# Transformer layer: two FFNs, two attention kinds, gated per-layer embedding

A Trainium2 kernel in raw Bass, and a series of changes to it. Each change is traced through the code, then its result is given.

The kernel runs one layer over 256 tokens of width 2048, so `T` is 2, `KC` is 16, and `KS` and `XU` are 8. SP streams weights through a ring of four `raw` slots; ACT rounds each slot into `w_high`, DVE forms the remainder in `w_rest`, and PE multiplies both parts into the bank pairs `acc[0]` (banks 0 and 1) and `acc[1]` (banks 2 and 3). PE transposes activations and the norm gains in `gain_in` through the `turn` banks 4 to 7 (the first gain goes through bank 2); ACT and DVE copy them out, the normed activations scaled by columns of `gain_T`. Buffers are reused: `h_high` starts at `turns_from`, where other tensors also lie, and `gain_in` is a piece of `branch`. Counting semaphores such as `turned`, `turn_high`, `turn_rest`, `w_used`, `w_rest_done`, `gain_turned` and `gain_T_ready` order the engines.

## The inputs

The reference program's inputs, by name, type and shape:

~~~text
x: float32 [1, 256, 2048]
p: float32 [1, 1, 256, 256]
g_ffn1_pre: float32 [1, 2048]
w_ffn1_gate: float32 [1, 2048, 5632]
w_ffn1_up: float32 [1, 2048, 5632]
w_ffn1_down: float32 [1, 5632, 2048]
g_ffn1_post: float32 [1, 2048]
g_mix_pre: float32 [1, 2048]
w_qkv: float32 [1, 2048, 4352]
b_qkv: float32 [1, 4352]
attn_sinks: float32 [1, 2, 8]
g_out_a: float32 [1, 1024]
g_out_b: float32 [1, 1024]
w_o: float32 [1, 2048, 2048]
b_o: float32 [1, 2048]
g_mix_post: float32 [1, 2048]
g_ffn2_pre: float32 [1, 2048]
w_ffn2_gate: float32 [1, 2048, 5632]
w_ffn2_up: float32 [1, 2048, 5632]
w_ffn2_down: float32 [1, 5632, 2048]
g_ffn2_post: float32 [1, 2048]
g_ple_pre: float32 [1, 2048]
w_ple_gate: float32 [1, 2048, 2048]
w_ple_proj: float32 [1, 256, 2048]
g_ple_post: float32 [1, 2048]
~~~

## The kernel

This version passes the check below. Parts that the changes do not touch are left out, as marked.

~~~python
from contextlib import ExitStack
import concourse.bass as bass
from concourse import mybir
F32 = mybir.dt.float32
F32R = mybir.dt.float32r
BF16 = mybir.dt.bfloat16
I32 = mybir.dt.int32
ALU = mybir.AluOpType
ACT = mybir.ActivationFunctionType
AX = mybir.AxisListType
P = 128
NB = 512
RING = 4
CPS = 2
EPS = 1e-6
HD = 64
WARM_1, WARM_2 = 6, 6
BIG = 1e30
VW = HD + 2
def layer_program(nc, x, p, g_ffn1_pre, w_ffn1_gate, w_ffn1_up, w_ffn1_down, g_ffn1_post,
                  g_mix_pre, w_qkv, b_qkv, attn_sinks, g_out_a, g_out_b, w_o, b_o, g_mix_post,
                  g_ffn2_pre, w_ffn2_gate, w_ffn2_up, w_ffn2_down, g_ffn2_post,
                  g_ple_pre, w_ple_gate, w_ple_proj, g_ple_post, out):
    _, S, D = x.shape
    F = w_ffn1_gate.shape[2]
    QKV = w_qkv.shape[2]
    PLE = p.shape[3]
    AW = g_out_a.shape[1]
    AH = AW // HD
    BH = attn_sinks.shape[1] * attn_sinks.shape[2]
    KVH = attn_sinks.shape[1]
    H = AH + BH
    T = S // P
    KC = D // P
    FC = F // P
    NBD = D // NB
    FB = F // NB
    CB = NB // P
    KS, FS = KC // CPS, FC // CPS
    QB, TAIL = QKV // NB, QKV % NB
    PC = PLE // P
# ... lines 42 to 46 left out
    S_QKV = S_DOWN1 + NBD * FS
    S_WO = S_QKV + (QB + 1) * KS
    S_FFN2 = S_WO + NBD * KS
    S_DOWN2 = S_FFN2 + 2 * KS * FB
    S_PROJ = S_DOWN2 + NBD * FS
    S_GATE = S_PROJ + NBD
    S_END = S_GATE + NBD * KS
    QH = 3 * AW
    KB = QH + BH * HD
    VB = KB + KVH * HD
    ZK, ZQ, ZKB = AW, 2 * AW, 2 * AW + BH * HD
    ZW = ZKB + KVH * HD
    QKV_BLOCKS = [(QH, NB), (KB, TAIL), (QH + NB, NB)] + [(part * AW + half * NB, NB)
                                                          for half in range(AW // NB) for part in range(3)]
    assert len(QKV_BLOCKS) == QB + 1 and sum(w for _, w in QKV_BLOCKS) == QKV
    B_QKV = 2 * FB + NBD
    B_WO = B_QKV + QB + 1
    B_FFN2 = B_WO + NBD
    B_PROJ = B_FFN2 + 2 * FB + NBD
    B_GATE = B_PROJ + NBD
    BPB = CB // CPS
    XU = KC // CPS
    U_X1 = 0
    U_H1 = U_X1 + XU
    U_MIX = U_H1 + BPB * FB
    U_O = U_MIX + XU
    U_X2 = U_O + XU
    U_H2 = U_X2 + XU
    U_P = U_H2 + BPB * FB
    U_PLE = U_P + 1
    UW = NB // BPB
    O_UNITS = list(range(XU // 2, XU)) + list(range(XU // 2))
    X_UNITS = list(range(XU))
    J_IN1, J_POST1, J_MIX, J_OB, J_OA, J_POSTM, J_IN2, J_POST2, J_PLE, J_POSTP = range(10)
    NJOB = 10
    OBLK = AW // NB
    squares = [T * (OBLK if j in (J_OA, J_OB) else NBD) for j in range(NJOB)]
    Q = [sum(squares[:j]) for j in range(NJOB + 1)]
    R_MIX, R_O, R_X2, R_PLE, R_OUT = (XU * k for k in range(5))
    CREDIT = 2
    PAIRS_B, PAIRS = BH // 2, H // 2
    NSLOT = (QB + 1) * KS
    L_KEYS = 2 * KS
    L_HEAD = L_KEYS + 2
    L_COUNT = L_KEYS + 4 * 5 + 3
    G_TAIL = (NSLOT - L_HEAD) // 2
    G_VALS = BH + AH // 2
    assert L_HEAD + 2 * (G_TAIL - 1) + 1 == NSLOT - 1 and G_TAIL - G_VALS < 4
    def slot_width(n):
        return TAIL if isinstance(n, int) and S_QKV + KS <= n < S_QKV + 2 * KS else NB
    def rows(w):
        return w[0].rearrange("(c p) n -> p c n", p=P)
    with ExitStack() as ctx:
        where = [(nc.sbuf_base + 127) // 128 * 128]
        def sb(name, shape, dt=F32):
            size = 4 if dt != BF16 else 2
            for d in shape[1:]:
                size *= d
            t = nc.alloc_sbuf_tensor_at(name, shape, dt, offset=where[0])
            where[0] += (size + 31) // 32 * 32
            return t
        def sem(name):
            return ctx.enter_context(nc.semaphore(name))
        raw = sb("raw", [P, RING, CPS, NB])
        w_high = sb("w_high", [P, RING, CPS, NB], F32R)
        w_rest = sb("w_rest", [P, RING, CPS, NB], F32R)
        x_high = sb("x_high", [P, KC, S], F32R)
        x_rest = sb("x_rest", [P, KC, S], F32R)
        resid = sb("resid", [P, T, D])
        branch = sb("branch", [P, T, D])
        silu_g = branch[:, 0, 0:T * NB].rearrange("p (t n) -> p t n", t=T)
        hidden = branch[:, 1, 0:T * NB].rearrange("p (t n) -> p t n", t=T)
        gain_row = sb("gain_row", [P, 2, NB])
        ident = sb("ident", [P, P])
        NG = 5
        G_FFN1, G_MIX, G_O, G_FFN2, G_PLE = (KC * k for k in range(NG))
        gain_in = branch[0:(NG - 1) * KC, 0, T * NB:T * NB + P]
        gain_T = sb("gain_T", [P, NG * KC])
        junk = sb("junk", [P, 2, NB], BF16)
        stat = sb("stat", [P, NJOB, T, NBD])
        ssum = sb("ssum", [P, NJOB, T])
        msq = sb("msq", [P, NJOB, T])
        rstd = sb("rstd", [P, NJOB, T])
        minus_half = sb("minus_half", [P, T])
        sinks = sb("sinks", [P, BH])
        spare = sb("spare", [P, 4])
        turns_from = where[0]
        h_high = sb("h_high", [P, FC, S], F32R)
        h_rest = sb("h_rest", [P, FC, S], F32R)
# ... lines 136 to 153 left out
        PTR = 4
        prob_T = sb("prob_T", [P, PTR, 3 * P])
        peak = sb("peak", [P, 2, T])
        neg_peak = sb("neg_peak", [P, 2, T])
        neg_sinks = sb("neg_sinks", [P, BH])
        sink_e = sb("sink_e", [P, BH, T])
        denom = sb("denom", [P, 2 * T])
        assert where[0] <= turns_to
        where[0] = turns_from
        p_sb = sb("p_sb", [P, T, PLE])
        assert where[0] <= turns_from + CPS * S * 4
        p_high = sb("p_high", [P, PC, S], F32R)
        p_rest = sb("p_rest", [P, PC, S], F32R)
        emb = sb("emb", [P, T, D])
        ple_row = sb("ple_row", [P, D])
        sig = sb("sig", [P, T, NB])
        gated = sb("gated", [P, T, NB])
        assert where[0] <= turns_to
        where[0] = turns_from
        gain1_in = sb("gain1_in", [KC, P])
        bank = [ctx.enter_context(nc.psum_tensor(f"bank{i}", [P, NB], F32)) for i in range(8)]
        acc = [bank[0:2], bank[2:4]]
        turn = bank[4:8]
        w_landed = [sem(f"w_landed{k}") for k in range(RING)]
        w_high_done, w_rest_done, w_used = sem("w_high_done"), sem("w_rest_done"), sem("w_used")
        x_landed = [sem(f"x_landed{k}") for k in range(XU)]
        gain1_landed, gains_landed = sem("gain1_landed"), sem("gains_landed")
        sinks_landed, p_landed = sem("sinks_landed"), sem("p_landed")
        row_landed = [sem("row_landed0"), sem("row_landed1")]
        bias_landed, mix_rows_landed = sem("bias_landed"), sem("mix_rows_landed")
        ple_row_landed, out_landed = sem("ple_row_landed"), sem("out_landed")
        pool_step, dve_step = sem("pool_step"), sem("dve_step")
        ident_ready, dist_ready = sem("ident_ready"), sem("dist_ready")
        gain_turned, gain_T_ready = sem("gain_turned"), sem("gain_T_ready")
        resid_ready = sem("resid_ready")
        turned = sem("turned")
        turn_high = sem("turn_high")
        turn_rest = sem("turn_rest")
        silu_ready, hidden_ready = sem("silu_ready"), sem("hidden_ready")
        squared, summed, rstd_ready = sem("squared"), sem("summed"), sem("rstd_ready")
# ... lines 194 to 202 left out
        def wait_prob_T(eng, h):
            if h < BH:
                eng.wait_ge(prob_T_b, h + 1)
            else:
                eng.wait_ge(prob_T_a, h - BH + 1)
        pair_bank, o_bank = bank[6], bank[7]
        def score_bank(g):
            return bank[0] if g > G_TAIL and (g - G_TAIL) % 2 else bank[4]
        def prob_bank(g):
            return bank[1] if g > G_TAIL and (g - G_TAIL) % 2 else bank[5]
        def blocks_for_pair(pr):
            if pr < PAIRS_B:
                return 2 if pr < PAIRS_B // 2 else 3
            return 5 if pr < (PAIRS_B + PAIRS) // 2 else 8
        def blocks_for_values(h):
            if h < BH:
                return 2
            return 6 if h < G_VALS else 9
        block = ctx.enter_context(nc.Block())
        @block.sync
        def _(sp):
            def load(n, k, src):
                if not (isinstance(n, int) and n < RING):
                    sp.wait_ge(w_rest_done, n - (RING - 1))
                sp.dma_start(raw[:, k, :, 0:src.shape[2]], src).then_inc(w_landed[k], 16)
            def load_block(n, w, slots, col, k0=0, s0=0, width=NB):
                v = rows(w)
                for s in range(s0, slots):
                    load(n + s, (k0 + s) % RING, v[:, CPS * s:CPS * s + CPS, bass.ds(col, width)])
            def ffn(n0, wg, wu, s0=0):
                load_block(n0, wg, KS, 0, s0=s0)
                load_block(n0 + KS, wu, KS, 0)
                with sp.Fori(1, FB) as i:
                    load_block(n0 + 2 * KS * i, wg, KS, NB * i)
                    load_block(n0 + KS + 2 * KS * i, wu, KS, NB * i)
            def down(n0, w, gain, blocks):
                with sp.Fori(0, NBD // 2) as j:
                    for h in range(2):
                        sp.wait_ge(branch_ready, CREDIT - 1 + blocks + 2 * j + h)
                        sp.dma_start(gain_row[:, h, :], gain[:, bass.ds(2 * NB * j + NB * h, NB)].to_broadcast([P, NB])
                                     ).then_inc(row_landed[h], 16)
                        load_block(n0 + FS * h + 2 * FS * j, w, FS, 2 * NB * j + NB * h, k0=FS * h)
            xv = x[0].rearrange("(t p) d -> p t d", p=P)
            for k in range(XU):
                sp.dma_start(resid[:, :, k * UW:(k + 1) * UW],
                             xv[:, :, k * UW:(k + 1) * UW]).then_inc(x_landed[k], 16)
                if k < RING or k % 2:
                    s = k if k < RING else RING + (k - RING) // 2
# ... lines 251 to 253 left out
            for i, (col, width) in enumerate(QKV_BLOCKS):
                if i == 0:
                    load_block(S_QKV, w_qkv, RING, col)
                    sp.wait_ge(w_used, S_QKV)
                    sp.dma_start(bias_row[:], b_qkv[:, :].to_broadcast([P, QKV])).then_inc(bias_landed, 16)
                load_block(S_QKV + KS * i, w_qkv, KS, col, s0=0 if i else RING, width=width)
            for nb in range(NBD):
                for s in range(KS):
                    if nb == 0 and s == RING:
                        sp.wait_ge(z_ready, QB + 1)
                        sp.dma_start(bias_row[:, 0:D], b_o[:, :].to_broadcast([P, D])).then_inc(mix_rows_landed, 16)
                        sp.dma_start(bias_row[:, D:2 * D], g_mix_post[:, :].to_broadcast([P, D])
                                     ).then_inc(mix_rows_landed, 16)
# ... lines 267 to 286 left out
            def step(ins):
                steps[0] += 1
                ins.then_inc(pool_step, 1)
                pool.wait_ge(pool_step, steps[0])
# ... lines 291 to 294 left out
            def factor(job):
                by = 4.0 if job in (J_POST1, J_POST2) else 1.0
                width = AW if job in (J_OA, J_OB) else D
                pool.wait_ge(summed, job + 1)
                step(nc.gpsimd.tensor_scalar(msq[:, job, :], ssum[:, job, :], by / width, by * EPS,
                                             ALU.mult, ALU.add))
                nc.gpsimd.tensor_tensor(rstd[:, job, :], msq[:, job, :], minus_half[:], ALU.pow
                                        ).then_inc(rstd_ready, 1)
# ... lines 303 to 316 left out
        def _(pe):
            def use_slot(n, k, high, rest, chunk, pair, first, last, width=NB):
                pe.wait_ge(w_rest_done, n + 1)
                for c in range(CPS):
                    for t in range(T):
# ... lines 322 to 325 left out
                        nc.tensor.matmul(o, xh, w_rest[:, k, c, 0:width], start=False, stop=False)
                        ins = nc.tensor.matmul(o, xr, w_high[:, k, c, 0:width], start=False,
                                               stop=last and c == CPS - 1)
                ins.then_inc(w_used, 1)
            def turn_chunks(src, b):
                for c in range(CPS):
                    for t in range(T):
                        ins = nc.tensor.transpose(b[:, (c * T + t) * P:(c * T + t + 1) * P], src(t, c), ident[:])
                ins.then_inc(turned, 1)
            def turn_unit(src, u0, k, unit, sem_, need):
                pe.wait_ge(sem_, need)
                free = u0 + max(0, k - len(turn) + 1)
                if free:
                    pe.wait_ge(turn_rest, free)
                turn_chunks(lambda t, c: src(t, CPS * unit + c), turn[k % len(turn)])
            def lead_block(n0, b, u0, turn_k, units=X_UNITS, turned_before=0, width=NB):
                for k in range(turned_before, 2):
                    turn_k(k)
                for s in range(KS):
                    pe.wait_ge(turn_rest, u0 + s + 1)
                    use_slot(n0 + s, s % RING, x_high, x_rest, CPS * units[s], acc[b % 2], s == 0, s == KS - 1, width)
                    if s + 2 < KS and s + 2 >= turned_before:
                        turn_k(s + 2)
            def x_block(n0, b, units=X_UNITS, width=NB):
                for s in range(KS):
                    use_slot(n0 + s, s % RING, x_high, x_rest, CPS * units[s], acc[b % 2], s == 0, s == KS - 1, width)
            def resid_chunk(t, c):
                return resid[:, t, c * P:(c + 1) * P]
            def o_chunk(t, c):
                at = c * P if c < AW // P else ZQ + c * P - AW
                return z[:, t, at:at + P]
            def warm_up(times):
                for _ in range(times):
                    nc.tensor.matmul(bank[3][:, 0:P], ident[:], ident[:], start=True, stop=True)
            def turn_x(k):
                turn_unit(resid_chunk, U_X1, k, k, x_landed[k], 16)
                if k == 0:
                    pe.wait_ge(gain1_landed, 16)
                    nc.tensor.transpose(bank[2][:, 0:KC], gain1_in[:], ident[0:KC, 0:KC]).then_inc(gain_turned, 1)
                if k < 2:
                    warm_up(WARM_2)
            def turn_gains():
                pe.wait_ge(gains_landed, 16 * NG)
                pe.wait_ge(turn_rest, U_X1 + XU)
                n = (NG - 1) * KC
                nc.tensor.transpose(turn[3][:, 0:n], gain_in, ident[0:n, 0:n]).then_inc(gain_turned, 1)
            def ffn(n0, b0, u_x, u_h, f):
                even, odd = acc[b0 % 2], acc[(b0 + 1) % 2]
                def turn_hidden(i):
                    pe.wait_ge(hidden_ready, f * FB + i)
                    pe.wait_ge(turn_rest, u_h - BPB + BPB * i)
                    for j in range(BPB):
                        turn_chunks(lambda t, c: hidden[:, t, (CPS * j + c) * P:(CPS * j + c + 1) * P], turn[j])
                if f:
                    pe.wait_ge(biased, T * (NBD - 1))
                    lead_block(n0, b0, u_x, lambda k: turn_unit(resid_chunk, u_x, k, k, resid_ready, R_X2 + k + 1))
                    pe.wait_ge(biased, T * NBD)
                else:
                    lead_block(n0, b0, u_x, turn_x)
                    pe.wait_ge(gain_T_ready, 1)
                x_block(n0 + KS, b0 + 1)
                if not f:
                    turn_gains()
                with pe.Fori(1, FB) as i:
                    n = n0 + 2 * KS * i
                    pe.wait_ge(silu_ready, f * FB + i)
                    for s in range(KS):
                        use_slot(n + s, s % RING, x_high, x_rest, CPS * s, even, s == 0, s == KS - 1)
                        if s == 1:
                            turn_hidden(i)
                    pe.wait_ge(hidden_ready, f * FB + i)
                    for s in range(KS):
                        use_slot(n + KS + s, s % RING, x_high, x_rest, CPS * s, odd, s == 0, s == KS - 1)
                turn_hidden(FB)
            def down(n0, b0, u_h, f):
                pe.wait_ge(silu_ready, f * FB + FB)
                with pe.Fori(0, NBD // 2) as j:
                    for h in range(2):
                        pe.wait_ge(branch_ready, CREDIT - 1 + 2 * NBD * f + 2 * j + h)
                        for s in range(FS):
                            pe.wait_ge(turn_rest, u_h + s + 1)
                            use_slot(n0 + FS * h + s + 2 * FS * j, (FS * h + s) % RING, h_high, h_rest, CPS * s,
                                     acc[(b0 + h) % 2], s == 0, s == FS - 1)
            pe.wait_ge(ident_ready, 1)
            warm_up(WARM_1)
            ffn(S_FFN1, 0, U_X1, U_H1, 0)
            down(S_DOWN1, 2 * FB, U_H1, 0)
            def turn_shared_keys():
                pe.wait_ge(z_ready, 2)
                pe.wait_ge(swap_ready, 2 * T)
                pe.wait_ge(turn_rest, U_MIX + XU)
                for t in range(T):
                    nc.tensor.transpose(pair_bank[:, t * P:(t + 1) * P], z[:, t, ZKB:ZKB + P], ident[:])
                for t in range(T):
                    ins = nc.tensor.transpose(pair_bank[:, S + t * P:S + (t + 1) * P], k_swap[:, t, :], ident[:])
                ins.then_inc(pair_turned, 1)
            def turn_pair(pr):
                pe.wait_ge(z_ready, blocks_for_pair(pr))
                pe.wait_ge(pair_T_ready, pr + 1)
                if pr == 6:
                    pe.wait_ge(count_T_ready, 1)
                at = ZQ + pr * P if pr < PAIRS_B else (pr - PAIRS_B) * P
                for t in range(T):
                    ins = nc.tensor.transpose(pair_bank[:, t * P:(t + 1) * P], z[:, t, at:at + P], ident[:])
                if pr >= PAIRS_B:
                    for t in range(T):
# ... lines 432 to 434 left out
            def turn_count():
                pe.wait_ge(count_ready, 1)
                pe.wait_ge(pair_T_ready, 7)
                for c in range(3):
                    ins = nc.tensor.transpose(pair_bank[:, c * P:(c + 1) * P], count[:, c * P:(c + 1) * P], ident[:])
                ins.then_inc(count_turned, 1)
            def scores(g):
# ... lines 442 to 448 left out
                q = qk_T[lo:lo + HD, (g // 2) % 2, 0, :]
                if g < BH:
                    k = kb_T[lo:lo + HD, (g // (BH // KVH) + g) % 2, :]
                else:
                    k = qk_T[lo:lo + HD, (g // 2) % 2, 1, :]
                b = score_bank(g)
                nc.tensor.matmul(b[:, 0:S], q[:, P:S], k, start=True, stop=True)
                nc.tensor.matmul(b[:, S:S + P], q[:, 0:P], k[:, 0:P], start=True, stop=True).then_inc(scored, 1)
            def turn_prob(h):
                pe.wait_ge(prob_ready, h + 1)
# ... lines 459 to 463 left out
                for c in range(3):
                    ins = nc.tensor.transpose(prob_bank(h)[:, c * P:(c + 1) * P],
                                              prob[:, h % 2, c * P:(c + 1) * P], ident[:])
                ins.then_inc(prob_turned, 1)
            def weigh(h):
                wait_prob_T(pe, h)
                pe.wait_ge(z_ready, blocks_for_values(h))
                pe.wait_ge(ones_ready, 1)
                if h % 2 == 0 and h:
                    pe.wait_ge(o_ready, h // 2)
                v = AH + h // (BH // KVH) if h < BH else h - BH
                w = prob_T[:, h % PTR, :]
                o = [o_bank[:, (h % 2 * T + t) * VW:(h % 2 * T + t + 1) * VW] for t in range(T)]
                nc.tensor.matmul(o[1], w[:, 0:P], vals[:, 0, v, :], start=True, stop=False)
                nc.tensor.matmul(o[1], w[:, P:2 * P], vals[:, 1, v, :], start=False, stop=True)
                nc.tensor.matmul(o[0], w[:, 2 * P:3 * P], vals[:, 0, v, :], start=True, stop=True
                                 ).then_inc(weighed, 1)
            def turn_mix(k):
                turn_unit(resid_chunk, U_MIX, k, k, resid_ready, R_MIX + k + 1)
            turn_mix(0)
            turn_mix(1)
            for L in range(NSLOT):
                i, s = divmod(L, KS)
                if i == 0:
                    pe.wait_ge(turn_rest, U_MIX + s + 1)
                if i >= 2 and s == 0:
                    pe.wait_ge(z_ready, i - 1)
                use_slot(S_QKV + L, s % RING, x_high, x_rest, CPS * s, acc[(B_QKV + i) % 2], s == 0, s == KS - 1,
                         QKV_BLOCKS[i][1])
                if L + 2 < XU:
                    turn_mix(L + 2)
                g = (L - L_HEAD) // 2
# ... lines 496 to 516 left out
            def turn_o(k):
                turn_unit(o_chunk, U_O, k, O_UNITS[k], resid_ready, R_O + k + 1)
# ... lines 519 to 526 left out
            def turn_ple(k):
                turn_unit(resid_chunk, U_PLE, k, k, resid_ready, R_PLE + k + 1)
            pe.wait_ge(p_landed, 16)
            pe.wait_ge(turn_rest, U_P)
            turn_chunks(lambda t, c: p_sb[:, t, c * P:(c + 1) * P], turn[len(turn) - 1])
            pe.wait_ge(turn_rest, U_PLE)
            for nb in range(NBD):
                if nb < 2:
# ... lines 535 to 549 left out
        def _(act):
            def high(n, k):
                if isinstance(n, int) and n >= S_END:
                    return
                act.wait_ge(w_landed[k], 4 * n - 4 * k + 16)
                if not (isinstance(n, int) and n < RING):
                    act.wait_ge(w_used, n - (RING - 1))
                width = slot_width(n)
                nc.scalar.copy(w_high[:, k, :, 0:width], raw[:, k, :, 0:width]).then_inc(w_high_done, 1)
            def ahead(n, s0, count_, k0=0):
                for s in range(s0, s0 + count_):
                    high(n + s + RING, (k0 + s) % RING)
            def square(q, src, job, t, b):
                if not (isinstance(q, int) and q < 2):
                    act.wait_ge(squared, q - 1)
                nc.scalar.activation(junk[:, t % 2, :], src, ACT.Square, accum_out=stat[:, job, t, b]
                                     ).then_inc(squared, 1)
            def col(b):
                return slice(b, b + 1)
            def blk(b):
                return slice(b * NB, (b + 1) * NB)
            def x_unit(u0, k, unit, gain):
                act.wait_ge(turned, u0 + k + 1)
                for c in range(CPS):
                    ch = CPS * unit + c
                    ins = nc.scalar.activation(x_high[:, ch, :], turn[k % len(turn)][:, c * S:(c + 1) * S],
                                               ACT.Copy, scale=gain_T[:, gain + ch:gain + ch + 1])
                ins.then_inc(turn_high, 1)
            def square_resid(job, nb):
                for t in range(T):
                    square(Q[job] + T * nb + t, resid[:, t, blk(nb)], job, t, col(nb))
            def boundary(u0, gain, n0, job):
                act.wait_ge(gain_T_ready, 2)
                for k in range(XU):
                    x_unit(u0, k, k, gain)
                    if k >= RING:
                        high(n0 + k, k % RING)
                    if k % BPB == 1:
                        square_resid(job, k // BPB)
            def ffn(n0, b0, u_h, job):
                def silu(i):
                    act.wait_ge(w_used, n0 + KS + 2 * KS * i)
                    for t in range(T):
                        ins = nc.scalar.activation(silu_g[:, t, :], acc[b0 % 2][t][:], ACT.Silu,
                                                   scale=rstd[:, job, t:t + 1])
                    ins.then_inc(silu_ready, 1)
                def hidden_high(i):
                    for j in range(BPB):
                        act.wait_ge(turned, u_h - BPB + j + 1 + BPB * i)
                        nc.scalar.copy(h_high[:, bass.ds(CB * i - CB + CPS * j, CPS), :],
                                       turn[j][:].rearrange("p (c s) -> p c s", c=CPS)).then_inc(turn_high, 1)
                ahead(n0, KS - RING, RING - 1)
                act.wait_ge(rstd_ready, job + 1)
                silu(0)
                ahead(n0, KS - 1, KS + 1)
                with act.Fori(1, FB) as i:
                    n = n0 + 2 * KS * i
                    ahead(n, 0, 3)
                    hidden_high(i)
                    ahead(n, 3, KS - 4)
                    silu(i)
                    ahead(n, KS - 1, KS + 1)
                hidden_high(FB)
            def down(n0, b0, job):
                for nb in range(NBD):
                    n = n0 + FS * nb
                    ahead(n, 0, FS - 1, FS * nb)
                    act.wait_ge(w_used, n + FS)
                    for t in range(T):
                        square(Q[job] + T * nb + t, acc[(b0 + nb) % 2][t][:], job, t, col(nb))
                    ahead(n, FS - 1, 1, FS * nb)
            act.dma_start(gain1_in[:], g_ffn1_pre[0].rearrange("(c p) -> c p", p=P)).then_inc(gain1_landed, 16)
            act.wait_ge(ident_ready, 1)
            nc.scalar.activation(spare[:, 2:3], ident[:, 0:1], ACT.Silu)
            act.wait_ge(gain_T_ready, 1)
            for k in range(XU):
                x_unit(U_X1, k, k, G_FFN1)
                high(k, k % RING)
                if k % BPB == 1:
                    square_resid(J_IN1, k // BPB)
            for n, g in enumerate((g_mix_pre, None, g_ffn2_pre, g_ple_pre)):
                for src, at in [(g_out_a, 0), (g_out_b, AW // P)] if g is None else [(g, 0)]:
                    v = src[0].rearrange("(c p) -> c p", p=P)
                    act.dma_start(gain_in[n * KC + at:n * KC + at + v.shape[0], :], v).then_inc(gains_landed, 16)
            act.dma_start(sinks[:], attn_sinks.rearrange("a k g -> a (k g)").to_broadcast([P, BH])
                          ).then_inc(sinks_landed, 16)
            ffn(S_FFN1, 0, U_H1, J_IN1)
            down(S_DOWN1, 2 * FB, J_POST1)
            boundary(U_MIX, G_MIX, S_QKV, J_MIX)
            def pair_out(pr):
                act.wait_ge(pair_turned, pr + 2)
                if pr >= 2:
                    act.wait_ge(scored, 2 * pr - 2)
                n = 1 if pr < PAIRS_B else 2
                nc.scalar.copy(qk_T[:, pr % 2, 0:n, :], pair_bank[:, 0:n * S].rearrange("p (n s) -> p n s", n=n)
                               ).then_inc(pair_T_ready, 1)
            def exps(g):
                act.wait_ge(peak_ready, g + 1)
                if g >= 2:
                    act.wait_ge(prob_turned, g - 1)
                nc.scalar.activation(prob[:, g % 2, 0:S], score[:, g % 2, 0:S], ACT.Exp,
                                     bias=neg_peak[:, g % 2, 1:2], scale=HD ** -0.5)
                if g < BH:
                    nc.scalar.activation(sink_e[:, g, :], neg_peak[:, g % 2, :], ACT.Exp, bias=sinks[:, g:g + 1])
                nc.scalar.activation(prob[:, g % 2, S:S + P], score[:, g % 2, S:S + P], ACT.Exp,
                                     bias=neg_peak[:, g % 2, 0:1], scale=HD ** -0.5).then_inc(prob_ready, 1)
            def prob_T_out(h):
                act.wait_ge(prob_turned, h + 1)
                if h >= PTR:
                    act.wait_ge(weighed, h - PTR + 1)
                nc.scalar.copy(prob_T[:, h % PTR, :], prob_bank(h)[:, 0:3 * P]).then_inc(prob_T_b, 1)
            def square_o(job, b, t):
                at = (ZQ if job == J_OB else 0) + b * NB
                square(Q[job] + T * b + t, z[:, t, at:at + NB], job, t, col(b))
            act.wait_ge(sinks_landed, 16)
            for L in range(NSLOT):
                if L >= KS - RING:
# ... lines 667 to 673 left out
                elif L > L_KEYS:
                    if 0 <= g < BH:
                        prob_T_out(g)
                    if (L - L_KEYS) % 4 == 1:
                        pair_out((L - L_KEYS) // 4)
                for m in range(T * OBLK):
                    if L == L_HEAD + 2 * BH + 3 + 2 * m:
                        act.wait_ge(o_ready, BH // 2)
                        square_o(J_OB, m // T, m % T)
            for g in range(G_TAIL, H):
# ... lines 684 to 707 left out
            act.wait_ge(turned, U_P + 1)
            nc.scalar.copy(p_high[:].rearrange("p c s -> p (c s)"), turn[len(turn) - 1][:]).then_inc(turn_high, 1)
            act.dma_start(ple_row[:], g_ple_post[:, :].to_broadcast([P, D])).then_inc(ple_row_landed, 16)
            for nb in range(NBD):
                act.wait_ge(w_used, S_PROJ + nb + 1)
# ... lines 713 to 740 left out
        def _(dve):
            steps = [0]
            def step(ins):
                steps[0] += 1
                ins.then_inc(dve_step, 1)
                dve.wait_ge(dve_step, steps[0])
            def rest(n, k):
                if isinstance(n, int) and n >= S_END:
                    return
                dve.wait_ge(w_high_done, n + 1)
                width = slot_width(n)
                nc.vector.tensor_tensor(w_rest[:, k, :, 0:width], raw[:, k, :, 0:width],
                                        w_high[:, k, :, 0:width].bitcast(F32), ALU.subtract).then_inc(w_rest_done, 1)
            def ahead(n, s0, count_, k0=0):
                for s in range(s0, s0 + count_):
                    rest(n + s + RING, (k0 + s) % RING)
            def blk(b):
                return slice(b * NB, (b + 1) * NB)
            def reduce(job):
                dve.wait_ge(squared, Q[job + 1])
                nc.vector.reduce_sum(ssum[:, job, :], stat[:, job, :, 0:squares[job] // T], axis=AX.X
                                     ).then_inc(summed, 1)
            def x_rest_unit(u0, k, unit, gain):
                dve.wait_ge(turn_high, u0 + k + 1)
                for c in range(CPS):
                    ch = CPS * unit + c
                    ins = nc.vector.scalar_tensor_tensor(
                        out=x_rest[:, ch, :], in0=turn[k % len(turn)][:, c * S:(c + 1) * S],
                        scalar=gain_T[:, gain + ch:gain + ch + 1], in1=x_high[:, ch, :].bitcast(F32),
                        op0=ALU.mult, op1=ALU.subtract)
                ins.then_inc(turn_rest, 1)
            def add_branch(job):
                def update(k):
                    at = slice(k * UW, (k + 1) * UW)
                    for t in range(T):
                        ins = nc.vector.scalar_tensor_tensor(out=resid[:, t, at], in0=branch[:, t, at],
                                                             scalar=rstd[:, job, t:t + 1], in1=resid[:, t, at],
                                                             op0=ALU.mult, op1=ALU.add)
                    ins.then_inc(resid_ready, 1)
                return update
            def boundary(u0, gain, n0, update):
                dve.wait_ge(gain_T_ready, 2)
                update(0)
                for k in range(XU):
                    if k + 1 < XU:
                        update(k + 1)
                    x_rest_unit(u0, k, k, gain)
                    if k >= RING:
                        rest(n0 + k, k % RING)
            def ffn(n0, b0, u_h, job, f):
                def gate_up(i):
                    dve.wait_ge(w_used, n0 + 2 * KS + 2 * KS * i)
                    dve.wait_ge(silu_ready, f * FB + 1 + i)
                    for t in range(T):
                        ins = nc.vector.scalar_tensor_tensor(out=hidden[:, t, :], in0=acc[(b0 + 1) % 2][t][:],
                                                             scalar=rstd[:, job, t:t + 1], in1=silu_g[:, t, :],
                                                             op0=ALU.mult, op1=ALU.mult)
                    ins.then_inc(hidden_ready, 1)
                def hidden_rest(i):
                    for j in range(BPB):
                        chunks = bass.ds(CB * i - CB + CPS * j, CPS)
                        dve.wait_ge(turn_high, u_h - BPB + j + 1 + BPB * i)
                        nc.vector.tensor_tensor(h_rest[:, chunks, :], turn[j][:].rearrange("p (c s) -> p c s", c=CPS),
                                                h_high[:, chunks, :].bitcast(F32), ALU.subtract).then_inc(turn_rest, 1)
                ahead(n0, KS - RING, KS + RING - 1)
                dve.wait_ge(rstd_ready, job + 1)
                gate_up(0)
                if not f:
                    dve.wait_ge(gain_turned, 2)
                    nc.vector.tensor_copy(gain_T[:, KC:NG * KC], turn[3][:, 0:(NG - 1) * KC]).then_inc(gain_T_ready, 1)
                ahead(n0, 2 * KS - 1, 1)
                with dve.Fori(1, FB) as i:
                    n = n0 + 2 * KS * i
                    ahead(n, 0, 3)
                    hidden_rest(i)
                    ahead(n, 3, 2 * KS - 4)
                    gate_up(i)
                    ahead(n, 2 * KS - 1, 1)
                hidden_rest(FB)
            def down(n0, b0, job, f):
                for nb in range(NBD):
                    n = n0 + FS * nb
                    ahead(n, 0, FS - 1, FS * nb)
                    dve.wait_ge(row_landed[nb % 2], 16 * (2 * f + nb // 2 + 1))
                    for t in range(T):
                        if nb == NBD - 1 and t == T - 1:
                            reduce(job)
                        dve.wait_ge(squared, Q[job] + T * nb + t + 1)
                        ins = nc.vector.tensor_tensor(branch[:, t, blk(nb)], acc[(b0 + nb) % 2][t][:],
                                                      gain_row[:, nb % 2, :], ALU.mult)
                    ins.then_inc(branch_ready, 1)
                    ahead(n, FS - 1, 1, FS * nb)
                dve.wait_ge(branch_ready, CREDIT + (2 * f + 1) * NBD)
                dve.wait_ge(rstd_ready, job + 1)
            nc.vector.memset(spare[:, 0:1], 0.0).then_inc(branch_ready, CREDIT)
            dve.wait_ge(gain_turned, 1)
            nc.vector.tensor_copy(gain_T[:, 0:KC], bank[2][:, 0:KC]).then_inc(gain_T_ready, 1)
            dve.wait_ge(gain_T_ready, 1)
            for k in range(XU):
                x_rest_unit(U_X1, k, k, G_FFN1)
                rest(k, k % RING)
            reduce(J_IN1)
            ffn(S_FFN1, 0, U_H1, J_IN1, 0)
            down(S_DOWN1, 2 * FB, J_POST1, 0)
            boundary(U_MIX, G_MIX, S_QKV, add_branch(J_POST1))
            reduce(J_MIX)
            def project_out(i):
                col, width = QKV_BLOCKS[i]
                dve.wait_ge(w_used, S_QKV + KS * (i + 1))
                if col < 2 * AW:
                    parts = [(0, width, col, None)]
                elif col < QH:
                    parts = [(0, width, None, (col - 2 * AW) // HD)]
                elif col < KB:
                    parts = [(0, width, ZQ + col - QH, None)]
                else:
                    parts = [(0, VB - KB, ZKB, None), (VB - KB, width, None, AH)]
                for at, to, dst, head in parts:
                    for t in range(T):
                        src, b = acc[(B_QKV + i) % 2][t][:, at:to], bias_row[:, col + at:col + to]
                        if head is None:
                            o = z[:, t, dst:dst + to - at]
                        else:
                            o = vals[:, t, head:head + (to - at) // HD, 0:HD]
                            src = src.rearrange("p (h d) -> p h d", d=HD)
                            b = b.rearrange("p (h d) -> p h d", d=HD)
                        ins = nc.vector.scalar_tensor_tensor(out=o, in0=src, scalar=rstd[:, J_MIX, t:t + 1], in1=b,
                                                             op0=ALU.mult, op1=ALU.add)
                ins.then_inc(z_ready, 1)
            def table_b():
# ... lines 871 to 875 left out
                step(nc.vector.tensor_tensor(dist_b[:], dist_b[:], dist[:], ALU.add))
                dve.wait_ge(sinks_landed, 16)
                step(nc.vector.tensor_scalar(neg_sinks[:], sinks[:], -1.0, None, ALU.mult))
            def table_near():
                step(nc.vector.tensor_scalar(count[:], dist[:], float(P), None, ALU.is_le))
            def table_dilated(dil):
                step(nc.vector.tensor_scalar(bits[:], dist_i[:], dil - 1, None, ALU.bitwise_and))
                step(nc.vector.tensor_copy(dist_a[:], bits[:]))
                step(nc.vector.scalar_tensor_tensor(out=count[:], in0=dist_a[:], scalar=0.0, in1=count[:],
                                                    op0=ALU.is_equal, op1=ALU.add))
            def table_count():
                nc.vector.scalar_tensor_tensor(out=count[:], in0=dist[:], scalar=0.0, in1=count[:],
                                               op0=ALU.is_ge, op1=ALU.mult).then_inc(count_ready, 1)
                dve.wait_ge(count_ready, 1)
            def table_a():
                step(nc.vector.tensor_scalar(dist_a[:], count[:], 0.0, BIG, ALU.is_equal, ALU.mult))
                step(nc.vector.tensor_tensor(dist_a[:], dist_a[:], dist[:], ALU.add))
# ... lines 893 to 910 left out
            def prob_T_out(h):
                dve.wait_ge(prob_turned, h + 1)
                dve.wait_ge(weighed, h - PTR + 1)
                nc.vector.tensor_tensor(prob_T[:, h % PTR, :], prob_bank(h)[:, 0:3 * P], count_T[:], ALU.mult
                                        ).then_inc(prob_T_a, 1)
# ... lines 916 to 931 left out
            def scale_o(k):
                unit = O_UNITS[k]
                job = J_OA if unit < XU // 2 else J_OB
                at = unit * UW if unit < XU // 2 else ZQ - AW + unit * UW
                for t in range(T):
                    ins = nc.vector.tensor_scalar(z[:, t, at:at + UW], z[:, t, at:at + UW], rstd[:, job, t:t + 1],
                                                  None, ALU.mult)
                ins.then_inc(resid_ready, 1)
# ... lines 940 to 999 left out
            def gain_mix(nb, last):
                for t in range(T):
                    if last and t == T - 1:
                        reduce(J_POSTM)
                    dve.wait_ge(squared, Q[J_POSTM] + T * nb + t + 1)
                    ins = nc.vector.tensor_tensor(branch[:, t, blk(nb)], branch[:, t, blk(nb)],
                                                  bias_row[:, D + nb * NB:D + (nb + 1) * NB], ALU.mult)
                ins.then_inc(branch_ready, 1)
# ... lines 1008 to 1028 left out
            nc.vector.tensor_tensor(p_rest[:].rearrange("p c s -> p (c s)"), turn[len(turn) - 1][:],
                                    p_high[:].rearrange("p c s -> p (c s)").bitcast(F32), ALU.subtract
                                    ).then_inc(turn_rest, 1)
            for k in range(XU):
                if k + 1 < XU:
# ... lines 1034 to 1061 left out
_OUT = (1, 256, 2048)
def kernel(**inputs):
# ... lines 1064 to 1068 left out
    for name, value in inputs.items():
        a = _np.ascontiguousarray(value)
        arrays[f"in_{name}"] = a
        args[name] = nc.dram_tensor(f"in_{name}", a.shape, mybir.dt.from_np(a.dtype), kind="ExternalInput").ap()
    out = nc.dram_tensor("out_h", _OUT, F32, kind="ExternalOutput").ap()
# ... lines 1074 to 1077 left out
~~~

## The check

Each version is built for the chip and then run in the instruction-level simulator with its race detector on. The run must end, and the outputs must be finite and agree with the reference within bounds. A version can fail by a data race (a PSUM bank conflict among them), a semaphore race, a deadlock, NaN or inf, wrong values, a read of memory that it has not written, or a refusal by the build. The simulator fills memory that was never written with NaN and refuses most reads of bytes that still belong to an earlier tile.

## Change 1, to the kernel above

~~~diff
--- before.py
+++ after.py
@@ -805,9 +805,6 @@
                 ahead(n0, KS - RING, KS + RING - 1)
                 dve.wait_ge(rstd_ready, job + 1)
                 gate_up(0)
-                if not f:
-                    dve.wait_ge(gain_turned, 2)
-                    nc.vector.tensor_copy(gain_T[:, KC:NG * KC], turn[3][:, 0:(NG - 1) * KC]).then_inc(gain_T_ready, 1)
                 ahead(n0, 2 * KS - 1, 1)
                 with dve.Fori(1, FB) as i:
                     n = n0 + 2 * KS * i
@@ -834,7 +831,7 @@
                 dve.wait_ge(rstd_ready, job + 1)
             nc.vector.memset(spare[:, 0:1], 0.0).then_inc(branch_ready, CREDIT)
             dve.wait_ge(gain_turned, 1)
-            nc.vector.tensor_copy(gain_T[:, 0:KC], bank[2][:, 0:KC]).then_inc(gain_T_ready, 1)
+            nc.vector.tensor_copy(gain_T[:], bank[0][:, 0:NG * KC]).then_inc(gain_T_ready, 1)
             dve.wait_ge(gain_T_ready, 1)
             for k in range(XU):
                 x_rest_unit(U_X1, k, k, G_FFN1)
~~~

The copy that follows the first `gain_turned` now fills all of `gain_T` from `bank[0]`, and the later copy of the other gains from `turn[3]` is removed. Two things are to be checked: whether `bank[0][:, 0:NG * KC]` holds all five transposed gains when that copy reads it, and whether `gain_T_ready` still reaches every count that the engines wait for.

The first `gain_turned` increment comes from `nc.tensor.transpose(bank[2][:, 0:KC], gain1_in[:], ident[0:KC, 0:KC])` in `turn_x(0)`: one gain, 16 columns, in bank 2. Bank 0 belongs to `acc[0]`, which `lead_block` first hands to `use_slot` after `pe.wait_ge(turn_rest, u0 + s + 1)`, here a wait for 1. Until that wait passes, PE writes only banks 2 to 5: the gain, `warm_up` and two `turn` banks. DVE raises `turn_rest` in `x_rest_unit`, which stands after the copy. DVE therefore reads 80 columns of `bank[0]` while no instruction has written any of them. The other gains go to `turn[3]`, never to bank 0.

`gain_T_ready` is now raised once, by this copy. `act.wait_ge(gain_T_ready, 2)` and `dve.wait_ge(gain_T_ready, 2)` in the two `boundary` functions cannot pass, which is a second fault. Both stand after the first `ffn` and `down`, while the copy stands before the first `x_rest_unit`, so the read of unwritten PSUM is met first.

Verdict: it reads memory that it has not written, or goes out of bounds.

Result: the version read memory that it had not written, or went out of bounds.

~~~text
RuntimeError: Attempt to read data for psum tensor bank0 (id: 1) accessed memory that's uninitialized
~~~

## Change 2, to the kernel above

~~~diff
--- before.py
+++ after.py
@@ -120,7 +120,6 @@
         ident = sb("ident", [P, P])
         NG = 5
         G_FFN1, G_MIX, G_O, G_FFN2, G_PLE = (KC * k for k in range(NG))
-        gain_in = branch[0:(NG - 1) * KC, 0, T * NB:T * NB + P]
         gain_T = sb("gain_T", [P, NG * KC])
         junk = sb("junk", [P, 2, NB], BF16)
         stat = sb("stat", [P, NJOB, T, NBD])
@@ -170,6 +169,7 @@
         gated = sb("gated", [P, T, NB])
         assert where[0] <= turns_to
         where[0] = turns_from
+        gain_in = sb("gain_in", [(NG - 1) * KC, P])
         gain1_in = sb("gain1_in", [KC, P])
         bank = [ctx.enter_context(nc.psum_tensor(f"bank{i}", [P, NB], F32)) for i in range(8)]
         acc = [bank[0:2], bank[2:4]]
@@ -366,9 +366,9 @@
                     warm_up(WARM_2)
             def turn_gains():
                 pe.wait_ge(gains_landed, 16 * NG)
-                pe.wait_ge(turn_rest, U_X1 + XU)
+                pe.wait_ge(gain_T_ready, 1)
                 n = (NG - 1) * KC
-                nc.tensor.transpose(turn[3][:, 0:n], gain_in, ident[0:n, 0:n]).then_inc(gain_turned, 1)
+                nc.tensor.transpose(bank[2][:, 0:n], gain_in[0:n, :], ident[0:n, 0:n]).then_inc(gain_turned, 1)
             def ffn(n0, b0, u_x, u_h, f):
                 even, odd = acc[b0 % 2], acc[(b0 + 1) % 2]
                 def turn_hidden(i):
@@ -382,10 +382,9 @@
                     pe.wait_ge(biased, T * NBD)
                 else:
                     lead_block(n0, b0, u_x, turn_x)
-                    pe.wait_ge(gain_T_ready, 1)
+                    turn_gains()
+                    pe.wait_ge(gain_T_ready, 2)
                 x_block(n0 + KS, b0 + 1)
-                if not f:
-                    turn_gains()
                 with pe.Fori(1, FB) as i:
                     n = n0 + 2 * KS * i
                     pe.wait_ge(silu_ready, f * FB + i)
@@ -621,18 +620,19 @@
             act.dma_start(gain1_in[:], g_ffn1_pre[0].rearrange("(c p) -> c p", p=P)).then_inc(gain1_landed, 16)
             act.wait_ge(ident_ready, 1)
             nc.scalar.activation(spare[:, 2:3], ident[:, 0:1], ACT.Silu)
+            act.wait_ge(x_landed[0], 16)
+            for n, g in enumerate((g_mix_pre, None, g_ffn2_pre, g_ple_pre)):
+                for src, at in [(g_out_a, 0), (g_out_b, AW // P)] if g is None else [(g, 0)]:
+                    v = src[0].rearrange("(c p) -> c p", p=P)
+                    act.dma_start(gain_in[n * KC + at:n * KC + at + v.shape[0], :], v).then_inc(gains_landed, 16)
+            act.dma_start(sinks[:], attn_sinks.rearrange("a k g -> a (k g)").to_broadcast([P, BH])
+                          ).then_inc(sinks_landed, 16)
             act.wait_ge(gain_T_ready, 1)
             for k in range(XU):
                 x_unit(U_X1, k, k, G_FFN1)
                 high(k, k % RING)
                 if k % BPB == 1:
                     square_resid(J_IN1, k // BPB)
-            for n, g in enumerate((g_mix_pre, None, g_ffn2_pre, g_ple_pre)):
-                for src, at in [(g_out_a, 0), (g_out_b, AW // P)] if g is None else [(g, 0)]:
-                    v = src[0].rearrange("(c p) -> c p", p=P)
-                    act.dma_start(gain_in[n * KC + at:n * KC + at + v.shape[0], :], v).then_inc(gains_landed, 16)
-            act.dma_start(sinks[:], attn_sinks.rearrange("a k g -> a (k g)").to_broadcast([P, BH])
-                          ).then_inc(sinks_landed, 16)
             ffn(S_FFN1, 0, U_H1, J_IN1)
             down(S_DOWN1, 2 * FB, J_POST1)
             boundary(U_MIX, G_MIX, S_QKV, J_MIX)
@@ -805,9 +805,6 @@
                 ahead(n0, KS - RING, KS + RING - 1)
                 dve.wait_ge(rstd_ready, job + 1)
                 gate_up(0)
-                if not f:
-                    dve.wait_ge(gain_turned, 2)
-                    nc.vector.tensor_copy(gain_T[:, KC:NG * KC], turn[3][:, 0:(NG - 1) * KC]).then_inc(gain_T_ready, 1)
                 ahead(n0, 2 * KS - 1, 1)
                 with dve.Fori(1, FB) as i:
                     n = n0 + 2 * KS * i
@@ -839,6 +836,8 @@
             for k in range(XU):
                 x_rest_unit(U_X1, k, k, G_FFN1)
                 rest(k, k % RING)
+            dve.wait_ge(gain_turned, 2)
+            nc.vector.tensor_copy(gain_T[:, KC:NG * KC], bank[2][:, 0:(NG - 1) * KC]).then_inc(gain_T_ready, 1)
             reduce(J_IN1)
             ffn(S_FFN1, 0, U_H1, J_IN1, 0)
             down(S_DOWN1, 2 * FB, J_POST1, 0)
~~~

The later gains get their own `gain_in` at `turns_from`, are loaded earlier, and go through `bank[2]` between the first gate and up blocks. Two things are to be checked: whether PE's wait for `gain_T_ready` at 2 and DVE's wait for `gain_turned` at 2 can both be met, and whether `gain_in` is read before `h_high` overwrites its bytes.

In `turn_gains` PE waits for `gains_landed` at 80, which the five gain DMAs give, and for `gain_T_ready` at 1, which DVE's first copy gives. DVE reaches `dve.wait_ge(gain_turned, 2)` after eight `x_rest_unit` and eight `rest` calls, which are all that `lead_block` needs from it. So PE gets through `lead_block`, transposes into `bank[2]` and raises `gain_turned` to 2; DVE copies and raises `gain_T_ready` to 2; PE goes on. The first wait keeps the transpose behind DVE's read of the earlier gain in `bank[2]`, and the second keeps `x_block`, which uses `acc[1]`, behind the new copy.

`gain_in` shares its 512 bytes per row with `h_high[:, 0, 0:128]`. ACT first writes there in `hidden_high(1)`, after waiting for `turned` at 9. `turn_x` gives eight counts, and the ninth comes from `turn_hidden(1)`, behind `turn_gains` in PE's program. The Trainium skill's page "TensorE: Matmul & The Clock Gate" states that matmuls complete in program order, so the gain transpose has read `gain_in`, and its DMAs have landed, before the overwrite.

Verdict: it passes the check.

Result: the version passed the check.

## Change 3, to the kernel above

~~~diff
--- before.py
+++ after.py
@@ -120,7 +120,6 @@
         ident = sb("ident", [P, P])
         NG = 5
         G_FFN1, G_MIX, G_O, G_FFN2, G_PLE = (KC * k for k in range(NG))
-        gain_in = branch[0:(NG - 1) * KC, 0, T * NB:T * NB + P]
         gain_T = sb("gain_T", [P, NG * KC])
         junk = sb("junk", [P, 2, NB], BF16)
         stat = sb("stat", [P, NJOB, T, NBD])
@@ -170,6 +169,7 @@
         gated = sb("gated", [P, T, NB])
         assert where[0] <= turns_to
         where[0] = turns_from
+        gain_in = sb("gain_in", [(NG - 1) * KC, P])
         gain1_in = sb("gain1_in", [KC, P])
         bank = [ctx.enter_context(nc.psum_tensor(f"bank{i}", [P, NB], F32)) for i in range(8)]
         acc = [bank[0:2], bank[2:4]]
@@ -366,9 +366,8 @@
                     warm_up(WARM_2)
             def turn_gains():
                 pe.wait_ge(gains_landed, 16 * NG)
-                pe.wait_ge(turn_rest, U_X1 + XU)
                 n = (NG - 1) * KC
-                nc.tensor.transpose(turn[3][:, 0:n], gain_in, ident[0:n, 0:n]).then_inc(gain_turned, 1)
+                nc.tensor.transpose(turn[3][:, 0:n], gain_in[0:n, :], ident[0:n, 0:n]).then_inc(gain_turned, 1)
             def ffn(n0, b0, u_x, u_h, f):
                 even, odd = acc[b0 % 2], acc[(b0 + 1) % 2]
                 def turn_hidden(i):
@@ -384,8 +383,6 @@
                     lead_block(n0, b0, u_x, turn_x)
                     pe.wait_ge(gain_T_ready, 1)
                 x_block(n0 + KS, b0 + 1)
-                if not f:
-                    turn_gains()
                 with pe.Fori(1, FB) as i:
                     n = n0 + 2 * KS * i
                     pe.wait_ge(silu_ready, f * FB + i)
@@ -480,6 +477,7 @@
                                  ).then_inc(weighed, 1)
             def turn_mix(k):
                 turn_unit(resid_chunk, U_MIX, k, k, resid_ready, R_MIX + k + 1)
+            turn_gains()
             turn_mix(0)
             turn_mix(1)
             for L in range(NSLOT):
~~~

`gain_in` moves to its own tensor at `turns_from`, and PE's `turn_gains`, without its `turn_rest` wait, moves from the first `ffn` to just before `turn_mix(0)`. Two things are to be checked: whether `gain_in` still holds the gains when PE transposes it, and whether DVE's wait for `gain_turned` at 2 inside `ffn` can be met in PE's new order.

`gain_in` and `h_high` both start at `turns_from`, so `gain_in` shares the first 512 bytes of partitions 0 to 63 with `h_high[:, 0, 0:128]`. ACT issues the gain DMAs and never waits for them; `pe.wait_ge(gains_landed, 16 * NG)` stands in `turn_gains`, which PE now reaches after `down`. In `hidden_high(1)` ACT writes chunks 0 and 1 of `h_high` after waiting for `turned` at 9. That count comes from `turn_hidden(1)`, which waits on `hidden_ready` and `turn_rest`. Nothing in this chain carries `gains_landed`, so the DMA's write and ACT's write to the same bytes are unordered, and the late transpose would read hidden values as gains.

After `gate_up(0)` DVE waits for `gain_turned` at 2, with only 1 given. It has prepared slots 0 to 18 of the first `ffn`, so PE stops at slot 19, short of `turn_gains`: a deadlock, the second fault. `turn_hidden(1)` follows slot 17, and ACT's preceding `ahead(n, 0, 3)` needs `w_used` only up to 19, so the racing write happens before that standstill.

Verdict: it fails with a data race.

Result: the version failed with a data race.

~~~text
RaceCondition: Single-core race (core 0)
WRITE(h_high_67) without proper synchronization with prior op WRITE(gain_in_97) that updates gains_landed to 16, but this WRITE only waited on gains_landed >= 0. The prior op is SDMA packets on HWDGE queue of Activation (qActDynamicHW) engines 0,1,2,3,4,5,6,7,8,9,10,11,12,13,14,15 (#1 on engine 0).
Prior Instruction I-6761 : ACT DMACopy out=[dt.float32@gain_in_97_set:[[128, 16], [1, 128]]] in=[dt.float32@in_g_mix_pre_set:[[128, 16], [1, 128]]] queue=qActDynamicHW mode=Copy oob_is_err=True cce_op=AluOpType.bypass single_packet=False ant_dge_precooked=True  update:S[gains_landed]+=16
Current Instruction I-6852 : ACT TensorCopy out=[dt.float32r@h_high_67_set:R[Activation_tmp_6861][[11264, 128], [1, 512]]] in=[dt.float32@bank4_set:[[512, 128], [1, 512]]]  update:S[turn_high]++1
~~~

## Change 4, to the kernel above

~~~diff
--- before.py
+++ after.py
@@ -366,9 +366,8 @@
                     warm_up(WARM_2)
             def turn_gains():
                 pe.wait_ge(gains_landed, 16 * NG)
-                pe.wait_ge(turn_rest, U_X1 + XU)
                 n = (NG - 1) * KC
-                nc.tensor.transpose(turn[3][:, 0:n], gain_in, ident[0:n, 0:n]).then_inc(gain_turned, 1)
+                nc.tensor.transpose(turn[3][:, 0:n], gain_in[0:n, :], ident[0:n, 0:n]).then_inc(gain_turned, 1)
             def ffn(n0, b0, u_x, u_h, f):
                 even, odd = acc[b0 % 2], acc[(b0 + 1) % 2]
                 def turn_hidden(i):
~~~

`turn_gains` loses its wait on `turn_rest`, and its transpose names `gain_in[0:n, :]` in place of `gain_in`. Two things are to be checked: whether the waits in `lead_block` already order the transpose into `turn[3]` after the last `x_rest_unit` that reads that bank, and whether `gain_in[0:n, :]` covers the same rows and columns as `gain_in`.

`lead_block` runs eight steps, and each begins with `pe.wait_ge(turn_rest, u0 + s + 1)`. With `U_X1` at 0 the last step waits for 8, the very count that the removed line asked for. PE passes it before `x_block` and therefore before `turn_gains`. The earlier users of `turn[3]` are units 3 and 7. For unit 7, ACT's `x_unit` reads the bank and raises `turn_high` to 8; DVE's `x_rest_unit` waits for that, reads the bank and raises `turn_rest` to 8. All reads of `turn[3]` are finished when PE transposes the gains into it. `turn_hidden`, which comes next, writes only `turn[0]` and `turn[1]`.

`gain_in` is `branch[0:(NG - 1) * KC, 0, T * NB:T * NB + P]`, which is 64 rows of 128 columns. In `turn_gains`, `n = (NG - 1) * KC` is also 64. The slice `gain_in[0:n, :]` keeps rows 0 to 63 and every column, so the operand names the same bytes, and `ident[0:n, 0:n]` still matches its 64 partitions.

Verdict: it passes the check.

Result: the version passed the check.

## Change 5, on top of change 2

~~~diff
--- before.py
+++ after.py
@@ -779,7 +779,6 @@
                     ins.then_inc(resid_ready, 1)
                 return update
             def boundary(u0, gain, n0, update):
-                dve.wait_ge(gain_T_ready, 2)
                 update(0)
                 for k in range(XU):
                     if k + 1 < XU:
~~~

DVE's `boundary` no longer waits for `gain_T_ready` to reach 2 before its first update. Two things are to be checked: whether the waits DVE still makes order the `tensor_copy` into `gain_T[:, KC:NG * KC]` before the reads in `x_rest_unit`, and whether ACT's `x_unit` calls in its own `boundary` remain ordered after that copy.

In the version it starts from, DVE's copy into `gain_T[:, KC:NG * KC]` stands before the first `ffn` and raises `gain_T_ready` to 2 on completion. PE takes `pe.wait_ge(gain_T_ready, 2)` before `x_block`, whose eight slots bring `w_used` to `n0 + 2 * KS`. DVE's `gate_up(0)` waits for exactly that count. DVE has thus passed a wait that depends on its own copy having completed, long before `boundary`. This matters because the Trainium skill's page "VectorE: DVE Perf Modes" says that the DRAIN alone does not make a same-engine read-after-write safe. `update(0)` does not read `gain_T`.

ACT's own `boundary` still opens with `act.wait_ge(gain_T_ready, 2)`, so its `x_unit` calls read the later gains only after the copy. Those calls also bind DVE a second time. Before them `turn_high` stands at eight plus `BPB * FB`, which is `U_MIX`; `x_rest_unit` waits for `u0 + k + 1`, and count `U_MIX + 1` comes only from ACT's first `x_unit` behind that wait.

Verdict: it passes the check.

Result: the version passed the check.

## Change 6, to the kernel above

~~~diff
--- before.py
+++ after.py
@@ -805,9 +805,6 @@
                 ahead(n0, KS - RING, KS + RING - 1)
                 dve.wait_ge(rstd_ready, job + 1)
                 gate_up(0)
-                if not f:
-                    dve.wait_ge(gain_turned, 2)
-                    nc.vector.tensor_copy(gain_T[:, KC:NG * KC], turn[3][:, 0:(NG - 1) * KC]).then_inc(gain_T_ready, 1)
                 ahead(n0, 2 * KS - 1, 1)
                 with dve.Fori(1, FB) as i:
                     n = n0 + 2 * KS * i
@@ -842,6 +839,8 @@
             reduce(J_IN1)
             ffn(S_FFN1, 0, U_H1, J_IN1, 0)
             down(S_DOWN1, 2 * FB, J_POST1, 0)
+            dve.wait_ge(gain_turned, 2)
+            nc.vector.tensor_copy(gain_T[:, KC:NG * KC], turn[3][:, 0:(NG - 1) * KC]).then_inc(gain_T_ready, 1)
             boundary(U_MIX, G_MIX, S_QKV, add_branch(J_POST1))
             reduce(J_MIX)
             def project_out(i):
~~~

DVE's copy of the later gains from `turn[3]` to `gain_T`, with its wait on `gain_turned`, moves from the first `ffn` to just after the first `down`. Two things are to be checked: whether DVE's writes to `branch` in `down` are ordered after PE's read of `gain_in`, and whether `turn[3]` keeps the transposed gains until the copy has read them.

`gain_in` lies in `branch[0:64, 0, 1024:1152]`. In `down` DVE writes `branch[:, t, blk(nb)]`, and only block 2 with `t` at 0, columns 1024 to 1535, covers those bytes. That multiply waits for `squared` from ACT's `square` of the same block, and ACT squares only after `act.wait_ge(w_used, n + FS)`. PE gives those `w_used` counts in its own `down`, behind `turn_gains` in its program, and PE's matmuls complete in program order. The transpose has read `gain_in` before DVE overwrites it, without DVE's earlier wait on `gain_turned`.

`turn[3]` is bank 7. After `turn_gains`, `turn_hidden` writes `turn[0]` and `turn[1]`, and `down` writes banks 0 to 3. The next writer of bank 7 is `turn_mix(3)`, which waits for `resid_ready` at 4. DVE raises `resid_ready` in `update`, and `boundary` calls it only after `dve.wait_ge(gain_T_ready, 2)`, which the moved copy satisfies on completion. The copy's own wait for `gain_turned` at 2 needs nothing from DVE's later work, and ACT's `boundary` receives its 2 from the same copy.

Verdict: it passes the check.

Result: the version passed the check.
